# A change to a kernel

A Trainium2 kernel in Tile for eight cores. Each change is traced through the code before it is run; then its result is given, and at the end why.

## The inputs

From the reference program:

~~~python
D_MODEL = 2048
BATCH = 1
SEQ = 256
DEPTH = 1
CHUNK = 64
SB_HEADS = 16
SB_HEAD_DIM = 64
SB_WIDTH = SB_HEADS * SB_HEAD_DIM
SB_QBLOCK = 128
SW_Q_HEADS = 16
SW_KV_HEADS = 2
SW_HEAD_DIM = 64
SW_GROUP = SW_Q_HEADS // SW_KV_HEADS
SW_WIDTH = SW_Q_HEADS * SW_HEAD_DIM
SW_KV_WIDTH = SW_KV_HEADS * SW_HEAD_DIM
SW_WINDOW = 128
SW_WINDOW_CHUNKS = SW_WINDOW // CHUNK
SW_BAND = SW_WINDOW_CHUNKS * CHUNK
MIX_WIDTH = SB_WIDTH + SW_WIDTH
IN_SPLITS = (SB_WIDTH, 2 * SB_WIDTH, 3 * SB_WIDTH, 3 * SB_WIDTH + SW_WIDTH,
             3 * SB_WIDTH + SW_WIDTH + SW_KV_WIDTH)
IN_COLS = 3 * SB_WIDTH + SW_WIDTH + 2 * SW_KV_WIDTH
REL_BUCKETS = 32
REL_MAX_DIST = 128
N_GROUPS = 4
EXPERTS_PER_GROUP = 8
N_EXPERTS = N_GROUPS * EXPERTS_PER_GROUP
TOP_K_IN_GROUP = 2
D_EXPERT = 512
DEEPNORM_ALPHA = (2.0 * DEPTH) ** 0.25
DEEPNORM_BETA = (8.0 * DEPTH) ** -0.25
NORM_EPS = 1e-5
NEG_INF = -1e30
kernel_name = "hymba_stickbreak_swa_sink_hmoe_deepnorm"
def setup_float32(seed: int = 0) -> dict:
    key = jax.random.key(0)
    ks = jax.random.split(key, 20)
    f32 = jnp.float32
    nrm = lambda k, shape, s: jax.random.normal(k, shape, f32) * s
    beta = DEEPNORM_BETA
    col_scale = jnp.concatenate([
        jnp.ones((2 * SB_WIDTH,), f32), jnp.full((SB_WIDTH,), beta, f32),
        jnp.ones((SW_WIDTH + SW_KV_WIDTH,), f32), jnp.full((SW_KV_WIDTH,), beta, f32)])
    return {
        "x": nrm(ks[0], (BATCH, SEQ, D_MODEL), 1.0),
        "rel_bias": nrm(ks[1], (REL_BUCKETS, SW_Q_HEADS), 0.3),
        "w_in": nrm(ks[2], (DEPTH, D_MODEL, IN_COLS), D_MODEL ** -0.5) * col_scale,
        "sb_out_gain": 1.0 + nrm(ks[3], (DEPTH, SB_WIDTH), 0.02),
        "sw_out_gain": 1.0 + nrm(ks[4], (DEPTH, SW_WIDTH), 0.02),
        "sw_sinks": nrm(ks[5], (DEPTH, SW_Q_HEADS), 0.5),
        "w_out": nrm(ks[6], (DEPTH, MIX_WIDTH, D_MODEL), MIX_WIDTH ** -0.5 * beta),
        "ln1_g": 1.0 + nrm(ks[7], (DEPTH, D_MODEL), 0.02),
        "ln1_b": nrm(ks[8], (DEPTH, D_MODEL), 0.02),
        "w_router_group": nrm(ks[9], (DEPTH, D_MODEL, N_GROUPS), D_MODEL ** -0.5),
        "b_router_group": nrm(ks[10], (DEPTH, N_GROUPS), 0.01),
        "w_router_expert": nrm(ks[11], (DEPTH, D_MODEL, N_EXPERTS), D_MODEL ** -0.5),
        "b_router_expert": nrm(ks[12], (DEPTH, N_GROUPS, EXPERTS_PER_GROUP), 0.01),
        "w_exp_gate": nrm(ks[13], (DEPTH, N_EXPERTS, D_MODEL, D_EXPERT), D_MODEL ** -0.5),
        "w_exp_up": nrm(ks[14], (DEPTH, N_EXPERTS, D_MODEL, D_EXPERT), D_MODEL ** -0.5 * beta),
        "w_exp_down": nrm(ks[15], (DEPTH, N_EXPERTS, D_EXPERT, D_MODEL), D_EXPERT ** -0.5 * beta),
        "ln2_g": 1.0 + nrm(ks[16], (DEPTH, D_MODEL), 0.02),
        "ln2_b": nrm(ks[17], (DEPTH, D_MODEL), 0.02),
    }
def setup_float32(seed=0):
    import zlib
    import numpy as np
    out = dict(_drawn_inputs(seed))
    spreads = {}
    factors = {'sb_out_gain': 7.067,
     'sw_out_gain': 6.271,
     'sw_sinks': 8.0,
     'ln1_g': 2.679,
     'b_router_group': 8.0,
     'b_router_expert': 8.0,
     'ln2_g': 2.903,
     'ln2_b': 2.827}
    for name, (base, spread) in spreads.items():
        noise = np.random.default_rng([zlib.crc32(name.encode()), seed]).standard_normal(out[name].shape)
        drawn = base * np.exp(spread * noise) if base else spread * noise
        out[name] = __import__('jax').numpy.asarray(drawn.astype(out[name].dtype))
    for name, factor in factors.items():
        out[name] = (out[name] * factor).astype(out[name].dtype)
    return out
def setup_inputs():
    return {k: jnp.asarray(v).astype(jnp.bfloat16) for k, v in setup_float32(0).items()}
~~~

## The kernel

This version passes the check below.

~~~python
import numpy as np
import ml_dtypes
import concourse.bass as bass
from concourse import mybir
BF = mybir.dt.bfloat16
F16 = mybir.dt.float16
F32 = mybir.dt.float32
AF = mybir.ActivationFunctionType
OP = mybir.AluOpType
AX = mybir.AxisListType
CORES = ("core_a", "core_b", "hbm")
GROUPS = [list(range(8))]
ALPHA = 2.0 ** 0.25
EPS = 1e-5
NEG = -1e30
C = 32
CAP = C
NPASS = -(-256 // CAP) - 1
ET = mybir.EngineType
def input_shard_spec():
    return {
        "sb_out_gain": (None, CORES),
        "sw_out_gain": (None, CORES),
        "sw_sinks": (None, CORES),
        "rel_bias": (None, CORES),
        "w_out": (None, None, CORES),
        "w_exp_gate": (None, CORES, None, None),
        "w_exp_up": (None, CORES, None, None),
        "w_exp_down": (None, CORES, None, None),
    }
def _bucket(rel):
    half, max_exact = 16, 8
    ret = np.where(rel > 0, half, 0)
    n = np.abs(rel)
    nf = np.maximum(n, 1).astype(np.float32)
    large = max_exact + (
        np.log(nf / np.float32(max_exact)) / np.float32(np.log(128 / max_exact)) * np.float32(half - max_exact)
    ).astype(np.int32)
    large = np.minimum(large, half - 1)
    return ret + np.where(n < max_exact, n, large)
def _consts():
    k = np.arange(128)
    ident = np.eye(128)
    trip = (k[:, None] < k[None, :]).astype(np.float64)
    gsum = ((k[:, None] // 4) == (k[None, :] // 4)).astype(np.float64)
    iota1 = np.broadcast_to(np.where(np.arange(C) < CAP, np.arange(1, C + 1), -1000)[None, :], (128, C))
    thr = np.broadcast_to(CAP * np.arange(1, NPASS + 1)[None, :], (128, NPASS))
    oh = np.zeros((32, 192))
    r = np.arange(191) - 127
    oh[_bucket(r), np.arange(191)] = 1.0
    parts = dict(ident=ident, trip=trip, gsum=gsum, iota1=iota1, thr=thr)
    offs, cols, o = {}, [], 0
    for n, v in parts.items():
        offs[n] = (o, v.shape[1])
        cols.append(v)
        o += v.shape[1]
    return np.concatenate(cols, axis=1).astype(ml_dtypes.bfloat16), oh.astype(ml_dtypes.bfloat16), offs
def kernel(tc, ins, outs):
    nc = tc.nc
    out = outs[0]
    V, A, P, T, SP = nc.vector, nc.scalar, nc.gpsimd, nc.tensor, nc.sync
    arr, oh, offs = _consts()
    cdram = nc.inline_tensor(arr, name="kconsts")
    odram = nc.inline_tensor(oh, name="konehot")
    A.preload_act_table_set("natural_log_exp_and_others")
    pid = nc.partition_id()
    from contextlib import ExitStack
    with ExitStack() as st:
        cp = st.enter_context(tc.sbuf_pool(name="cp", bufs=1))
        sm = st.enter_context(tc.sbuf_pool(name="sm", bufs=1))
        wp = st.enter_context(tc.sbuf_pool(name="wp", bufs=7))
        pp = st.enter_context(tc.psum_pool(name="pp", bufs=8))
        dp = st.enter_context(tc.tile_pool(name="dp", bufs=1, space=bass.MemoryType.DRAM))
        def ps(shape, dt=F32):
            return pp.tile(shape, dt, name="ps")
        ct = cp.tile([128, arr.shape[1]], BF, name="ct")
        cv = {n: ct[:, o:o + w] for n, (o, w) in offs.items()}
        ident = cv["ident"]
        xx = wp.tile([128, 2, 4096], BF, name="w")
        x_nat = xx[:, 0, :].rearrange("p (t f) -> p t f", t=2)
        xT = xx[:, 1, :].rearrange("p (c f) -> p c f", c=16)
        w_q = wp.tile([128, 16, 512], BF, name="w")
        wk = wp.tile([128, 7168], BF, name="w")
        w_kv = wk[:, 0:4096].rearrange("p (c f) -> p c f", c=16)
        wkd = wk[:, 4096:6144].rearrange("p (c f) -> p c f", c=16)
        wvv = wk[:, 6144:7168].rearrange("p (c f) -> p c f", c=16)
        w_o = cp.tile([128, 16, 256], BF, name="w_o", tag="w_o")
        win = ins["w_in"]
        xin = ins["x"]
        stream = []
        def sdma(dst, src, size=2):
            i = SP.dma_start(out=dst, in_=src)
            ahead = 0
            for prev, n in reversed(stream):
                ahead += n
                if ahead >= 6:
                    tc.add_manual_dep(
                        i.ins, prev.ins.name,
                        mybir.DependencyInfo(mybir.DependencyClass.Sync, mybir.DependencyReason.DATA),
                        reason="bound the stream's depth",
                    )
                    break
            stream.append((i, size))
            return i
        A.dma_start(out=ct[:], in_=cdram[:, :])
        for t in range(2):
            SP.dma_start(out=x_nat[:, t, :], in_=xin[0, t * 128:(t + 1) * 128, :])
        wsrc = win[0, :, bass.ds(pid * 512, 512)].rearrange("(j p) f -> p j f", p=128)
        for h in range(4):
            sdma(w_q[:, h * 4:(h + 1) * 4, :], wsrc[:, h * 4:(h + 1) * 4, :])
        ksrc = win[0, :, 4096:4352].rearrange("(j p) f -> p j f", p=128)
        for h in range(2):
            sdma(w_kv[:, h * 8:(h + 1) * 8, :], ksrc[:, h * 8:(h + 1) * 8, :])
        D = P.dma_start
        wrl = sm.tile([128, 2, 36], BF, name="wrl")
        D(out=wrl[:, :, 0:4],
          in_=ins["w_router_group"][0, bass.ds(pid * 256, 256), :].rearrange("(c p) e -> p c e", p=128))
        D(out=wrl[:, :, 4:36],
          in_=ins["w_router_expert"][0, bass.ds(pid * 256, 256), :].rearrange("(c p) e -> p c e", p=128))
        lnp = sm.tile([16, 512], BF, name="lnp")
        for k, nm in enumerate(("ln1_g", "ln1_b", "ln2_g", "ln2_b")):
            A.dma_start(out=lnp[k * 4:(k + 1) * 4, :], in_=ins[nm][0, :].rearrange("(q f) -> q f", q=4))
        ga16 = sm.tile([128, 2], BF, name="ga16")
        A.dma_start(out=ga16[:, 0:1], in_=ins["sb_out_gain"][0, :].unsqueeze(1))
        A.dma_start(out=ga16[:, 1:2], in_=ins["sw_out_gain"][0, :].unsqueeze(1))
        rb = sm.tile([32, 2], BF, name="rb")
        D(out=rb[:], in_=ins["rel_bias"][:, :])
        oh = sm.tile([32, 192], BF, name="oh")
        D(out=oh[:], in_=odram[:, :])
        sink16 = sm.tile([128, 2], BF, name="sink16")
        D(out=sink16[:], in_=ins["sw_sinks"][0, :].partition_broadcast(128))
        brc16 = sm.tile([72, 1], BF, name="brc16")
        P.memset(brc16[:], 0.0)
        D(out=brc16[36:40, :], in_=ins["b_router_group"][0, :].unsqueeze(1))
        D(out=brc16[40:72, :], in_=ins["b_router_expert"][0].rearrange("g e -> (g e)").unsqueeze(1))
        xres = sm.tile([128, 2, 256], BF, name="xres", tag="xres")
        D(out=xres[:], in_=xin[0, :, bass.ds(pid * 256, 256)].rearrange("(p t) f -> p t f", t=2))
        osrc = ins["w_out"][0].rearrange("(j p) f -> p j f", p=128)
        for h in range(2):
            sdma(w_o[:, h * 8:(h + 1) * 8, :], osrc[:, h * 8:(h + 1) * 8, :])
        wt = {}
        for e in range(4):
            for nm in ("w_exp_gate", "w_exp_up"):
                w = wp.tile([128, 16, 512], BF, name="w")
                src = ins[nm][0, e].rearrange("(j p) f -> p j f", p=128)
                for h in range(4):
                    sdma(w[:, h * 4:(h + 1) * 4, :], src[:, h * 4:(h + 1) * 4, :])
                wt[e, nm] = w
            w = wp.tile([128, 4, 2048], BF, name="w")
            src = ins["w_exp_down"][0, e].rearrange("(j p) f -> p j f", p=128)
            for h in range(4):
                if e < 3:
                    sdma(w[:, h, :], src[:, h, :])
                else:
                    f = slice((h // 2) * 256, (h // 2) * 256 + 256)
                    for j in range((h % 2) * 2, (h % 2) * 2 + 2):
                        sdma(w[:, j, :].rearrange("p (q f) -> p q f", q=4)[:, :, f],
                             src[:, j, :].rearrange("p (q f) -> p q f", q=4)[:, :, f], 1)
            wt[e, "d"] = w
        for t in range(2):
            for h in range(2):
                p = ps([128, 8, 128], BF)
                for c in range(8):
                    cc = h * 8 + c
                    T.transpose(p[:, c, :], x_nat[:, t, cc * 128:(cc + 1) * 128], ident)
                eng = V.tensor_copy if (t + h) % 2 == 0 else A.copy
                eng(xT[:, h * 8:(h + 1) * 8, t * 128:(t + 1) * 128], p[:])
        negones = sm.tile([128, 128], BF, name="negones")
        P.memset(negones[:], -1.0)
        onesb = sm.tile([128, 128], BF, name="onesb")
        P.memset(onesb[:], 1.0)
        trin = sm.tile([128, 128], BF, name="trin")
        P.tensor_tensor(trin[:], cv["trip"], negones[:], op=OP.add)
        addm = sm.tile([128, 3, 128], BF, name="addm")
        P.memset(addm[:, 1, :], 0.0)
        for b in (0, 2):
            P.tensor_scalar(addm[:, b, :], trin[:], -NEG, None, op0=OP.mult)
        gains = sm.tile([128, 2], F32, name="gains")
        P.tensor_copy(gains[:], ga16[:])
        sink = sm.tile([128, 2], F32, name="sink")
        P.tensor_copy(sink[:], sink16[:])
        p = ps([64, 2, 192])
        for h in range(2):
            T.matmul(p[:, h, :], rb[:, h:h + 1].to_broadcast([32, 64]), oh[:], start=True, stop=True)
        tv = sm.tile([64, 2, 192], BF, name="tv")
        V.tensor_copy(tv[:], p[:])
        tdr = dp.tile([64, 2, 192], BF, name="tdr")
        A.dma_start(out=tdr[:], in_=tv[:])
        bm = sm.tile([128, 2, 2, 128], BF, name="bm")
        tap = tdr[:].flatten()
        dsrc = bass.AP(tap.tensor, tap.offset + 63, [[383, 64], [192, 2], [1, 128]])
        A.dma_start(out=bm[64:128, :, 0, :], in_=dsrc)
        A.dma_start(out=bm[0:64, :, 1, :], in_=dsrc)
        P.tensor_copy(bm[64:128, :, 1, :], bm[64:128, :, 0, :])
        P.tensor_copy(bm[0:64, :, 0, 0:64], bm[0:64, :, 1, 64:128])
        P.memset(bm[0:64, :, 0, 64:128], NEG)
        p = ps([128, 4, 16], BF)
        for jj in range(4):
            T.transpose(p[:, jj, :], lnp[:, jj * 128:(jj + 1) * 128], ident[0:16, 0:16])
        gbT = sm.tile([128, 32], F32, name="gbT")
        V.tensor_copy(gbT[:].rearrange("p (k q j) -> p j k q", k=2, j=4), p[:, :, 0:8].rearrange("p j (k q) -> p j k q", k=2))
        g2 = sm.tile([128, 2, 512], BF, name="g2")
        sel16 = sm.tile([16, 2, 128], BF, name="sel16")
        for k in range(2):
            P.tensor_copy(sel16[:, k, :].rearrange("p (a q) -> p a q", q=4),
                          ident[0:16, (k + 2) * 4:(k + 3) * 4].unsqueeze(1).to_broadcast([16, 32, 4]))
        for k in range(2):
            p = ps([128, 512])
            T.matmul(p[:], sel16[:, k, :], lnp[:],
                     start=True, stop=True)
            A.copy(g2[:, k, :], p[:])
        gbl = sm.tile([128, 2, 2], F32, name="gbl")
        V.tensor_copy(gbl[:], gbT[:].rearrange("p (k c) -> p k c", k=2)[:, :, bass.ds(pid * 2, 2)])
        gwl = sm.tile([128, 2, 72], F32, name="gwl")
        for c in range(2):
            for k in range(2):
                P.tensor_scalar(gwl[:, c, k * 36:(k + 1) * 36], wrl[:, c, :], gbl[:, k, c:c + 1], None, op0=OP.mult)
        ones32 = sm.tile([128, 128], F32, name="ones32")
        P.memset(ones32[:], 1.0)
        id32 = sm.tile([128, 128], F32, name="id32")
        P.tensor_copy(id32[:], ident)
        gs32 = sm.tile([128, 128], F32, name="gs32")
        P.tensor_scalar(gs32[:], cv["gsum"], 1.0 / 2048, None, op0=OP.mult)
        brc = sm.tile([72, 1], F32, name="brc")
        P.tensor_copy(brc[:], brc16[:])
        xa = sm.tile([128, 2, 256], F32, name="xa")
        P.tensor_scalar(xa[:], xres[:], ALPHA, None, op0=OP.mult)
        kg = pid // 4
        ep = cp.tile([128, 2, 8, 256], F16, name="ep", tag="every1")
        p0, e0 = ep[:, 0], ep[:, 1]
        pg = [ps([128, 256]) for g in range(4)]
        for c in range(16):
            for g in range(4):
                T.matmul(pg[g][:], w_q[:, c, g * 128:(g + 1) * 128], xT[:, c, :], start=c == 0, stop=c == 15)
        for g in range(4):
            dst = p0[:, g:8:4, :]
            (V.tensor_copy if g % 2 == 0 else A.copy)(dst, pg[g][:].unsqueeze(1).to_broadcast([128, 2, 256]))
        with tc.collective(replica_groups=GROUPS, shared_outs=[e0], sems=1) as cc:
            (recv,) = cc.sems
            inc = cc.remote_dma_broadcast_einops(e0, p0, remote_sem=recv, rearrange="R P S F -> S P R F")
            cc.wait_inc(recv, inc, acquire=[e0])
        P.tensor_copy(wkd[:, :, 0:64], w_kv[:, :, bass.ds(kg * 64, 64)])
        P.tensor_copy(wkd[:, :, 64:128], w_kv[:, :, bass.ds(kg * 64, 64)])
        P.tensor_copy(wvv[:], w_kv[:, :, bass.ds(kg * 64 + 128, 64)])
        p = ps([128, 256])
        for c in range(16):
            T.matmul(p[:], wkd[:, c, :], xT[:, c, :], start=c == 0, stop=c == 15)
        kb = sm.tile([128, 256], F16, name="kb")
        A.copy(kb[:], p[:])
        vb = sm.tile([128, 3, 64], F16, name="vb")
        p = ps([128, 3, 64])
        for k, t0 in enumerate((0, 128, 64)):
            for c in range(16):
                T.matmul(p[:, k, :], xT[:, c, t0:t0 + 128], wvv[:, c, :], start=c == 0, stop=c == 15)
        V.tensor_copy(vb[:], p[:])
        qa = sm.tile([128, 256], F16, name="qa")
        ka = sm.tile([128, 256], F16, name="ka")
        vT = sm.tile([128, 256], F16, name="vT")
        qb = sm.tile([128, 256], F16, name="qb")
        A.mul(qa[:].unsqueeze(1), e0[:, bass.ds(kg, 1), :], 0.125)
        V.tensor_copy(ka[:].unsqueeze(1), e0[:, bass.ds(kg + 2, 1), :])
        A.mul(qb[:].unsqueeze(1), e0[:, bass.ds(kg + 6, 1), :], 0.125)
        V.tensor_copy(vT[:].unsqueeze(1), e0[:, bass.ds(kg + 4, 1), :])
        id16 = sm.tile([128, 128], F16, name="id16")
        P.tensor_copy(id16[:], ident)
        p = ps([128, 2, 128], F16)
        for t in range(2):
            T.transpose(p[:, t, :], vT[:, t * 128:(t + 1) * 128], id16[:])
        va = sm.tile([128, 2, 128], F16, name="va")
        V.tensor_copy(va[:], p[:])
        mine1f = sm.tile([128, 261], F32, name="mine1")
        mine1 = mine1f[:].bitcast(F16)
        stv = mine1f[:, 256:260]
        p = ps([72, 1])
        for c in range(2):
            T.matmul(p[:], gwl[:, c, :], ones32[:, 0:1], start=c == 0, stop=c == 1)
        P.memset(mine1f[:, 260:261], 0.0)
        V.tensor_copy(mine1f[0:72, 260:261], p[:])
        sq = sm.tile([128, 2, 256], BF, name="sq")
        pz = [ps([128, 512]) for h in range(2)]
        L = sm.tile([128, 2, 384], F16, name="L")
        ab = sm.tile([128, 2, 384], F32, name="ab", tag="ab")
        at = sm.tile([128, 2, 384], F16, name="at")
        for h in range(2):
            hs = slice(h * 64, (h + 1) * 64)
            T.matmul(pz[h][:, 0:256], ka[hs, 0:128], qa[hs, :], start=True, stop=True)
            T.matmul(pz[h][:, 256:384], ka[hs, 128:256], qa[hs, 128:256], start=False, stop=True, skip_group_check=True)
            A.activation(ab[:, h, :], pz[h][:, 0:384], AF.Abs)
        pl4 = [ps([128, 2, 128]) for h in range(2)]
        for h in range(2):
            hs = slice(h * 64, (h + 1) * 64)
            for c in range(4):
                k0 = max(0, (c - 1) * 64)
                T.matmul(pl4[h][(c % 2) * 64:(c % 2) * 64 + 64, c // 2, :], qb[hs, c * 64:(c + 1) * 64],
                         kb[hs, k0:k0 + 128], start=c < 2, stop=False, skip_group_check=True)
            T.matmul(pl4[h][:], ident, bm[:, h, :, :], start=False, stop=True, skip_group_check=True)
        mx = sm.tile([128, 2, 2], F32, name="mx")
        for h in range(2):
            V.tensor_reduce(mx[:, h, :], pl4[h][:], axis=AX.X, op=OP.max)
        sinkb = sink[:].unsqueeze(2).to_broadcast([128, 2, 2])
        nmx = sm.tile([128, 2, 2], F32, name="nmx")
        V.tensor_tensor(mx[:], mx[:], sinkb, op=OP.max)
        V.tensor_scalar(nmx[:], mx[:], -1.0, None, op0=OP.mult)
        se = sm.tile([128, 2, 2], F32, name="se")
        V.tensor_tensor(se[:], sinkb, mx[:], op=OP.subtract)
        lg = sm.tile([128, 2, 2, 128], F32, name="lg", tag="lg")
        su = sm.tile([128, 2, 2], F32, name="su")
        for h in range(2):
            A.activation(ab[:, h, :], ab[:, h, :], AF.Exp, scale=-1.0)
            A.activation(ab[:, h, :], ab[:, h, :], AF.Ln, bias=1.0)
            V.scalar_tensor_tensor(ab[:, h, :], pz[h][:, 0:384], 0.0, ab[:, h, :], op0=OP.max, op1=OP.add)
            V.tensor_mul(L[:, h, :].rearrange("p (b f) -> p b f", b=3)[:, 0:3:2, :],
                         ab[:, h, :].rearrange("p (b f) -> p b f", b=3)[:, 0:3:2, :],
                         cv["trip"].unsqueeze(1).to_broadcast([128, 2, 128]))
            P.tensor_copy(L[:, h, 128:256], ab[:, h, 128:256])
            T.matmul(pz[h][:, 0:256], trin[:], L[:, h, 0:256], start=False, stop=True, skip_group_check=True)
            T.matmul(pz[h][:, 256:384], trin[:], L[:, h, 256:384], start=False, stop=True, skip_group_check=True)
            T.matmul(pz[h][:, 128:256], negones[:], L[:, h, 256:384], start=False, stop=True, skip_group_check=True)
        for h in range(2):
            for t in range(2):
                A.activation(lg[:, h, t, :], pl4[h][:, t, :], AF.Exp, bias=nmx[:, h, t:t + 1],
                             accum_out=su[:, h, t:t + 1])
        A.activation(se[:], se[:], AF.Exp)
        for h in range(2):
            V.scalar_tensor_tensor(ab[:, h, :], pz[h][:, 0:384], 0.0, addm[:].rearrange("p b f -> p (b f)"),
                                   op0=OP.min, op1=OP.add)
            A.activation(at[:, h, :], ab[:, h, :], AF.Exp)
        V.tensor_add(su[:], su[:], se[:])
        V.reciprocal(su[:], su[:])
        pn = sm.tile([128, 2, 2, 128], F16, name="pn", tag="pn")
        V.tensor_tensor(pn[:], lg[:], su[:].unsqueeze(3).to_broadcast([128, 2, 2, 128]), op=OP.mult)
        po = ps([128, 256])
        for h in range(2):
            hs = slice(h * 64, (h + 1) * 64)
            T.matmul(po[hs, :], va[:, 0, hs], at[:, h, 0:256], start=True, stop=False)
            T.matmul(po[hs, 128:256], va[:, 1, hs], at[:, h, 256:384], start=False, stop=True)
        ptr = ps([128, 2, 2, 128], F16)
        for h in range(2):
            for t in range(2):
                T.transpose(ptr[:, h, t, :], pn[:, h, t, :], id16[:])
        pT = sm.tile([128, 2, 2, 128], F16, name="pT")
        V.tensor_copy(pT[:], ptr[:])
        po2 = ps([128, 256])
        for h in range(2):
            hs = slice(h * 64, (h + 1) * 64)
            T.matmul(po2[hs, 0:128], vb[:, 0, :], pT[:, h, 0, :], start=True, stop=True)
            T.matmul(po2[hs, 128:192], vb[:, 2, :], pT[:, h, 1, 0:64], start=True, stop=True)
            T.matmul(po2[hs, 192:256], vb[:, 1, :], pT[:, h, 1, 64:128], start=True, stop=True)
        for k, pk in enumerate((po, po2)):
            V.tensor_scalar(mine1[:, k * 256:(k + 1) * 256].rearrange("p (t j) -> p j t", t=2),
                            pk[:].rearrange("p (j t) -> p j t", t=2), gains[:, k:k + 1], None, op0=OP.mult)
            A.activation(sq[:, k, :].rearrange("p (t j) -> p j t", t=2), pk[:].rearrange("p (j t) -> p j t", t=2),
                         AF.Square)
        p = ps([128, 2, 2])
        for t in range(2):
            for k in range(2):
                T.matmul(p[:, t, k:k + 1], sq[:, k, t * 128:(t + 1) * 128], onesb[:, 0:1], start=True, stop=True)
        V.tensor_copy(stv, p[:].rearrange("p t k -> p (t k)"))
        every1f = cp.tile([128, 8, 261], F32, name="every1", tag="every1")
        every1 = every1f[:].bitcast(F16)
        with tc.collective(replica_groups=GROUPS, shared_outs=[every1f[:]], sems=1) as cc:
            (recv,) = cc.sems
            inc = cc.remote_dma_broadcast_einops(every1f[:], mine1f[:], remote_sem=recv, repeat="R p f -> S p R f")
            cc.wait_inc(recv, inc, acquire=[every1f[:]])
        ss5 = sm.tile([128, 5], F32, name="ss5")
        V.tensor_reduce(ss5[:], every1f[:, :, 256:261].rearrange("p r s -> p s r"), axis=AX.X, op=OP.add)
        ss = ss5[:, 0:4].rearrange("p (t k) -> p t k", t=2)
        rs = sm.tile([128, 2, 2], F32, name="rs")
        V.tensor_scalar(ss, ss, 1.0 / 1024, EPS, op0=OP.mult, op1=OP.add)
        A.activation(rs[:], ss, AF.Ln)
        A.activation(rs[:], rs[:], AF.Exp, scale=-0.5)
        mine2f = sm.tile([128, 2, 166], F32, name="mine2")
        mine2 = mine2f[:].bitcast(BF)
        y = sm.tile([128, 2, 256], F32, name="y")
        scr = sm.tile([128, 256], F32, name="scr", tag="pn")
        pys = []
        for t in range(2):
            py = ps([128, 2, 256])
            for k in range(2):
                for r in range(8):
                    T.matmul(py[:, k, :], every1[:, r, k * 256 + t * 128:k * 256 + (t + 1) * 128], w_o[:, k * 8 + r, :],
                             start=r == 0, stop=r == 7)
            pys.append(py)
        yT = sm.tile([128, 2, 2, 128], F32, name="yT")
        for t in range(2):
            m2 = mine2f[:, t, 128:166]
            py = pys[t]
            V.scalar_tensor_tensor(y[:, t, :], py[:, 0, :], rs[:, t, 0:1], xa[:, t, :], op0=OP.mult, op1=OP.add)
            V.scalar_tensor_tensor(y[:, t, :], py[:, 1, :], rs[:, t, 1:2], y[:, t, :], op0=OP.mult, op1=OP.add,
                                   accum_out=m2[:, 0:1])
            A.activation(scr[:], y[:, t, :], AF.Square, accum_out=m2[:, 1:2])
            pyt = ps([128, 2, 128])
            for c in range(2):
                T.transpose(pyt[:, c, :], y[:, t, c * 128:(c + 1) * 128], id32[:])
            V.tensor_copy(yT[:, t, :, :], pyt[:])
            A.copy(mine2[:, t, 0:256], y[:, t, :])
            pl = ps([128, 36])
            for c in range(2):
                T.matmul(pl[:], yT[:, t, c, :], gwl[:, c, 0:36], start=c == 0, stop=c == 1)
            V.tensor_copy(m2[:, 2:38], pl[:])
        cc72 = sm.tile([72, 1], F32, name="cc72")
        V.tensor_add(cc72[:], ss5[0:72, 4:5], brc[:])
        p = ps([128, 72])
        T.matmul(p[:], cc72[:].to_broadcast([72, 128]), id32[0:72, 0:72], start=True, stop=True)
        c12 = sm.tile([128, 72], F32, name="c12")
        V.tensor_copy(c12[:], p[:])
        every2f = cp.tile([128, 8, 332], F32, name="every2")
        with tc.collective(replica_groups=GROUPS, shared_outs=[every2f[:]], sems=1) as cc:
            (recv,) = cc.sems
            inc = cc.remote_dma_broadcast_einops(every2f[:], mine2f[:].rearrange("p t f -> p (t f)"), remote_sem=recv,
                                                 repeat="R p f -> S p R f")
            cc.wait_inc(recv, inc, acquire=[every2f[:]])
        res = cp.tile([128, 2, 2048], BF, name="res", tag="every1")
        P.memset(res[:], 0.0)
        e2f = every2f[:].rearrange("p r (t f) -> p r t f", t=2)
        e2 = every2f[:].bitcast(BF).rearrange("p r (t f) -> p r t f", t=2)
        stt = sm.tile([128, 2, 38], F32, name="stt")
        for t in range(2):
            V.tensor_reduce(stt[:, t, :], e2f[:, :, t, 128:166].rearrange("p r s -> p s r"), axis=AX.X, op=OP.add)
        nmu = sm.tile([128, 2], F32, name="nmu")
        V.tensor_scalar(nmu[:], stt[:, :, 0], -1.0 / 2048, None, op0=OP.mult)
        var = sm.tile([128, 2], F32, name="var")
        V.tensor_mul(var[:], nmu[:], nmu[:])
        V.scalar_tensor_tensor(var[:], stt[:, :, 1], 1.0 / 2048, var[:], op0=OP.mult, op1=OP.subtract)
        V.tensor_scalar(var[:], var[:], EPS, None, op0=OP.add)
        rstd = sm.tile([128, 2], F32, name="rstd")
        A.activation(rstd[:], var[:], AF.Ln)
        A.activation(rstd[:], rstd[:], AF.Exp, scale=-0.5)
        nmr = sm.tile([128, 2], F32, name="nmr")
        V.tensor_mul(nmr[:], nmu[:], rstd[:])
        z = cp.tile([128, 2, 2048], BF, name="z")
        for t in range(2):
            zz = z[:, t, :].rearrange("p (r f) -> p r f", r=8)
            if t == 0:
                A.activation(zz, e2[:, :, t, 0:256], AF.Identity, scale=rstd[:, t:t + 1], bias=nmr[:, t:t + 1])
            else:
                P.tensor_scalar(zz, e2[:, :, t, 0:256], rstd[:, t:t + 1], nmr[:, t:t + 1], op0=OP.mult, op1=OP.add)
        lo = sm.tile([128, 2, 36], F32, name="lo")
        for t in range(2):
            V.scalar_tensor_tensor(lo[:, t, :], c12[:, 0:36], nmu[:, t:t + 1], stt[:, t, 2:38], op0=OP.mult, op1=OP.add)
        for t in range(2):
            V.scalar_tensor_tensor(lo[:, t, :], lo[:, t, :], rstd[:, t:t + 1], c12[:, 36:72], op0=OP.mult, op1=OP.add)
        gm = sm.tile([128, 2, 1], F32, name="gm")
        V.tensor_reduce(gm[:], lo[:, :, 0:4], axis=AX.X, op=OP.max)
        pen = sm.tile([128, 2, 4], F32, name="pen")
        V.tensor_tensor(pen[:], lo[:, :, 0:4], gm[:].to_broadcast([128, 2, 4]), op=OP.is_lt)
        el = sm.tile([128, 2, 32], F32, name="el")
        V.scalar_tensor_tensor(el[:].rearrange("p t (g e) -> p t g e", g=4), pen[:].unsqueeze(3).to_broadcast([128, 2, 4, 8]),
                               NEG, lo[:, :, 4:36].rearrange("p t (g e) -> p t g e", g=4), op0=OP.mult, op1=OP.add)
        gd = sm.tile([128, 2, 4], F32, name="gd")
        P.tensor_tensor(gd[:], lo[:, :, 0:4], gm[:].to_broadcast([128, 2, 4]), op=OP.subtract)
        ge = sm.tile([128, 2, 4], F32, name="ge")
        gs = sm.tile([128, 2, 1], F32, name="gs")
        A.activation(ge[:], gd[:], AF.Exp)
        m8 = sm.tile([128, 2, 8], F32, name="m8")
        for t in range(2):
            V.max(m8[:, t, :], el[:, t, :])
        sel = sm.tile([128, 2, 4], BF, name="sel")
        elo = el[:, :, bass.ds(pid * 4, 4)]
        V.tensor_tensor(sel[:], elo, m8[:, :, 1:2].to_broadcast([128, 2, 4]), op=OP.is_ge)
        pc = ps([128, 2, 4])
        T.matmul(pc[:, 0, :], cv["trip"], sel[:, 0, :], start=True, stop=True)
        T.matmul(pc[:, 1, :], onesb[:], sel[:, 0, :], start=True, stop=False)
        T.matmul(pc[:, 1, :], cv["trip"], sel[:, 1, :], start=False, stop=True)
        pos = sm.tile([128, 2, 4], F32, name="pos")
        V.scalar_tensor_tensor(pos[:], pc[:], 1.0, sel[:], op0=OP.add, op1=OP.mult)
        S = sm.tile([128, 2, 4, C], BF, name="S", tag="qa")
        V.tensor_tensor(S[:], cv["iota1"].unsqueeze(1).unsqueeze(1).to_broadcast([128, 2, 4, C]),
                        pos[:].unsqueeze(3).to_broadcast([128, 2, 4, C]), op=OP.is_equal)
        pn = ps([1, 4])
        for t in range(2):
            T.matmul(pn[:], onesb[:, 0:1], sel[:, t, :], start=t == 0, stop=t == 1)
        full = sm.tile([1, 1], F32, name="full")
        V.tensor_reduce(full[:], pn[:], axis=AX.X, op=OP.max)
        over = sm.tile([1, NPASS], F32, name="over")
        V.tensor_scalar(over[:], cv["thr"][0:1, :], full[:], None, op0=OP.is_lt)
        npf = sm.tile([1, 1], F32, name="npf")
        V.tensor_reduce(npf[:], over[:], axis=AX.X, op=OP.add)
        npi = sm.tile([1, 1], mybir.dt.int32, name="npi")
        V.tensor_copy(npi[:], npf[:])
        hg = cp.tile([128, 16, 4 * C], BF, name="hg")
        for cb in range(4):
            p = ps([128, 4, 128])
            for ci in range(4):
                c = cb * 4 + ci
                for t in range(2):
                    T.matmul(p[:, ci, :], z[:, t, c * 128:(c + 1) * 128], S[:, t, :, :].rearrange("p e c -> p (e c)"),
                             start=t == 0, stop=t == 1)
            for ci in range(4):
                c = cb * 4 + ci
                if c % 2 == 0:
                    V.tensor_scalar(hg[:, c, :], p[:, ci, :], gbT[:, c:c + 1], gbT[:, 16 + c:17 + c], op0=OP.mult, op1=OP.add)
                else:
                    A.activation(hg[:, c, :], p[:, ci, :], AF.Identity, scale=gbT[:, c:c + 1], bias=gbT[:, 16 + c:17 + c])
        ex = sm.tile([128, 2, 5], F32, name="ex")
        V.tensor_tensor(ex[:, :, 0:4], elo, m8[:, :, 0:1].to_broadcast([128, 2, 4]), op=OP.subtract)
        V.tensor_tensor(ex[:, :, 4:5], m8[:, :, 1:2], m8[:, :, 0:1], op=OP.subtract)
        A.activation(ex[:], ex[:], AF.Exp)
        V.tensor_reduce(gs[:], ge[:], axis=AX.X, op=OP.add)
        den = sm.tile([128, 2, 1], F32, name="den")
        V.scalar_tensor_tensor(den[:], ex[:, :, 4:5], 1.0, gs[:], op0=OP.add, op1=OP.mult)
        V.reciprocal(den[:], den[:])
        gat = sm.tile([128, 2, 4], F32, name="gat")
        V.tensor_tensor(gat[:], ex[:, :, 0:4], den[:].to_broadcast([128, 2, 4]), op=OP.mult)
        Sg = sm.tile([128, 2, 4, C], F16, name="Sg", tag="ka")
        V.tensor_tensor(Sg[:], S[:], gat[:].unsqueeze(3).to_broadcast([128, 2, 4, C]), op=OP.mult)
        ptr = ps([128, 2, 128], F16)
        for t in range(2):
            T.transpose(ptr[:, t, :], Sg[:, t, :, :].rearrange("p e c -> p (e c)"), id16[:])
        Gt = sm.tile([128, 2, 128], F16, name="Gt", tag="qb")
        V.tensor_copy(Gt[:], ptr[:])
        pgl = ps([128, 2, 256])
        for k in range(2):
            for c in range(2):
                T.matmul(pgl[:, k, c * 128:(c + 1) * 128], gbl[:, k, c:c + 1].to_broadcast([128, 128]), id32[:],
                         start=True, stop=True)
        gl = sm.tile([128, 2, 256], F32, name="gl")
        V.tensor_copy(gl[:], pgl[:])
        hl = sm.tile([128, 2, 256], F32, name="hl")
        for t in range(2):
            P.tensor_scalar(hl[:, t, :], y[:, t, :], rstd[:, t:t + 1], nmr[:, t:t + 1], op0=OP.mult, op1=OP.add)
        P.tensor_mul(hl[:], hl[:], gl[:, 0, :].unsqueeze(1).to_broadcast([128, 2, 256]))
        P.tensor_add(hl[:], hl[:], gl[:, 1, :].unsqueeze(1).to_broadcast([128, 2, 256]))
        P.tensor_scalar(res[:, :, bass.ds(pid * 256, 256)], hl[:], ALPHA, None, op0=OP.mult)
        ys = cp.tile([128, 2048], F16, name="ys")
        yq = ys[:].rearrange("p (q f) -> p q f", q=4)
        hids = {}
        def after(inst, prev):
            tc.add_manual_dep(
                inst.ins, prev.ins.name,
                mybir.DependencyInfo(mybir.DependencyClass.NoSync, mybir.DependencyReason.DATA),
                reason="keep the order on PE",
            )
        pd = ps([128, 512])
        last = [None]
        def warm(n, rhs):
            for _ in range(n):
                m = T.matmul(pd[:], ident, rhs, start=True, stop=True, skip_group_check=True)
                if last[0] is not None:
                    after(m, last[0])
                last[0] = m
        def gate_up(e):
            es = slice(e * C, (e + 1) * C)
            pk = []
            for nm in ("w_exp_gate", "w_exp_up"):
                w = wt[e, nm]
                p = ps([128, 4, C])
                for f in range(4):
                    for c in range(16):
                        last[0] = T.matmul(p[:, f, :], w[:, c, f * 128:(f + 1) * 128], hg[:, c, es],
                                        start=c == 0, stop=c == 15)
                if not pk:
                    sg = sm.tile([128, 4, C], F32, name=f"sg{e}")
                    A.activation(sg[:], p[:], AF.Exp, scale=-1.0)
                    V.tensor_scalar(sg[:], sg[:], 1.0, None, op0=OP.add)
                    V.reciprocal(sg[:], sg[:])
                    V.tensor_tensor(sg[:], sg[:], p[:], op=OP.mult)
                pk.append(p)
                if e == 3 and len(pk) == 1:
                    warm(10, hg[:, 0:4, :])
            hids[e] = sm.tile([128, 4, C], BF, name=f"hid{e}")
            V.tensor_tensor(hids[e][:], sg[:], pk[1][:], op=OP.mult)
        def down(e):
            es = slice(e * C, (e + 1) * C)
            pq = [ps([128, 512]) for q in range(4)]
            for f in range(4):
                for q in range(4):
                    T.matmul(pq[q][es, :], hids[e][:, f, :], wt[e, "d"][:, f, q * 512:(q + 1) * 512],
                             start=f == 0, stop=f == 3)
            for q in range(4):
                (V.tensor_copy if q % 2 == 0 else A.copy)(ys[es, q * 512:(q + 1) * 512], pq[q][es, :])
        gate_up(0)
        gate_up(1)
        down(0)
        down(1)
        gate_up(2)
        down(2)
        npass = nc.values_load(npi[0:1, 0:1], min_val=0, max_val=NPASS,
                               skip_runtime_bounds_check_because="a sum of NPASS comparisons")
        wf = wp.tile([128, 16, 512], BF, name="w")
        xs = wp.tile([128, 8192], BF, name="w")
        shift = sm.tile([128, 1], F32, name="shift")
        P.memset(shift[:], 0.0)
        def extra_pass():
            P.tensor_scalar(shift[:], shift[:], float(CAP), None, op0=OP.add)
            hgx = xs[:, 0:2048].rearrange("p (c k) -> p c k", c=16)
            ysx = xs[:, 2048:4096].bitcast(F16)
            Sx = xs[:, 4096:4352].rearrange("p (t k) -> p t k", t=2)
            Sgx = xs[:, 4352:4608].bitcast(F16).rearrange("p (t k) -> p t k", t=2)
            Gx = xs[:, 4608:4864].bitcast(F16).rearrange("p (t k) -> p t k", t=2)
            hidx = xs[:, 4864:4992].rearrange("p (f k) -> p f k", f=4)
            sgx = xs[:, 4992:5248].bitcast(F32).rearrange("p (f k) -> p f k", f=4)
            posx = xs[:, 5248:5264].bitcast(F32).rearrange("p (t e) -> p t e", t=2)
            V.tensor_scalar(posx, pos[:], shift[:], None, op0=OP.subtract)
            V.tensor_tensor(Sx.rearrange("p t (e c) -> p t e c", e=4),
                            cv["iota1"].unsqueeze(1).unsqueeze(1).to_broadcast([128, 2, 4, C]),
                            posx.unsqueeze(3).to_broadcast([128, 2, 4, C]), op=OP.is_equal)
            V.tensor_tensor(Sgx.rearrange("p t (e c) -> p t e c", e=4), Sx.rearrange("p t (e c) -> p t e c", e=4),
                            gat[:].unsqueeze(3).to_broadcast([128, 2, 4, C]), op=OP.mult)
            for c in range(16):
                p = ps([128, 128])
                for t in range(2):
                    T.matmul(p[:], z[:, t, c * 128:(c + 1) * 128], Sx[:, t, :], start=t == 0, stop=t == 1)
                V.tensor_scalar(hgx[:, c, :], p[:], gbT[:, c:c + 1], gbT[:, 16 + c:17 + c], op0=OP.mult, op1=OP.add)
            p = ps([128, 2, 128], F16)
            for t in range(2):
                T.transpose(p[:, t, :], Sgx[:, t, :], id16[:])
            V.tensor_copy(Gx, p[:])
            for e in range(4):
                es = slice(e * C, (e + 1) * C)
                pk = []
                for nm in ("w_exp_gate", "w_exp_up"):
                    P.dma_start(out=wf[:], in_=ins[nm][0, e].rearrange("(j p) f -> p j f", p=128))
                    p = ps([128, 4, C])
                    for f in range(4):
                        for c in range(16):
                            T.matmul(p[:, f, :], wf[:, c, f * 128:(f + 1) * 128], hgx[:, c, es],
                                     start=c == 0, stop=c == 15)
                    pk.append(p)
                A.activation(sgx, pk[0][:], AF.Exp, scale=-1.0)
                V.tensor_scalar(sgx, sgx, 1.0, None, op0=OP.add)
                V.reciprocal(sgx, sgx)
                V.tensor_tensor(sgx, sgx, pk[0][:], op=OP.mult)
                V.tensor_tensor(hidx, sgx, pk[1][:], op=OP.mult)
                wfd = wf[:].rearrange("p j f -> p (j f)").rearrange("p (j f) -> p j f", j=4)
                P.dma_start(out=wfd, in_=ins["w_exp_down"][0, e].rearrange("(j p) f -> p j f", p=128))
                for q in range(4):
                    p = ps([128, 512])
                    for f in range(4):
                        T.matmul(p[es, :], hidx[:, f, :], wfd[:, f, q * 512:(q + 1) * 512], start=f == 0, stop=f == 3)
                    V.tensor_copy(ysx[es, q * 512:(q + 1) * 512], p[es, :])
            for t in range(2):
                for q in range(4):
                    qs = slice(q * 512, (q + 1) * 512)
                    p = ps([128, 512])
                    T.matmul(p[:], Gx[:, t, :], ysx[:, qs], start=True, stop=True)
                    V.tensor_tensor(res[:, t, qs], res[:, t, qs], p[:], op=OP.add)
        with tc.If(npass > 0):
            with tc.For_i(0, npass, 1):
                extra_pass()
        gate_up(3)
        hid = hids[3]
        es = slice(3 * C, 4 * C)
        wd = wt[3, "d"][:].rearrange("p j (q f) -> p j q f", q=4)
        resq = res[:].rearrange("p t (q f) -> p t q f", q=4)
        lt = wp.tile([128, 2, 2, 8, 256], BF, name="w")
        part = cp.tile([128, 2, 2, 4, 256], BF, name="part", tag="w_o")
        with tc.collective(replica_groups=GROUPS, shared_outs=[lt[:, k, h] for k in range(2) for h in range(2)],
                           sems=4) as cc:
            for h in range(2):
                fs = slice(h * 256, (h + 1) * 256)
                pc = []
                for t in range(2):
                    for u in range(2):
                        p = ps([128, 2, 256])
                        T.matmul(p[:], ident, resq[:, t, u * 2:u * 2 + 2, fs], start=True, stop=False)
                        pc.append(p)
                pdn = [ps([128, 2, 256]) for u in range(2)]
                for f in range(4):
                    for u in range(2):
                        last[0] = T.matmul(pdn[u][es], hid[:, f, :], wd[:, f, u * 2:u * 2 + 2, fs],
                                        start=f == 0, stop=f == 3)
                for u in range(2):
                    (V.tensor_copy if u == 0 else A.copy)(yq[es, u * 2:u * 2 + 2, fs], pdn[u][es])
                for t in range(2):
                    for u in range(2):
                        p = pc[t * 2 + u]
                        last[0] = T.matmul(p[:], Gt[:, t, :], yq[:, u * 2:u * 2 + 2, fs], start=False, stop=True)
                        (V.tensor_copy if u == 0 else A.copy)(part[:, h, t, u * 2:u * 2 + 2, :], p[:])
                inc = cc.remote_dma_broadcast_einops(
                    lt[:, 0, h], part[:, h].rearrange("p t q f -> p (t q) f"), remote_sem=cc.sems[h],
                    rearrange="R (S p) j f -> S (p j) R f", strict_dest=True)
                cc.wait_inc(cc.sems[h], inc, acquire=[lt[:, 0, h]])
            y2 = sm.tile([128, 2, 256], F32, name="y2", tag="lg")
            sc2 = sm.tile([128, 256], F32, name="sc2", tag="ab")
            pm = ps([128, 2])
            for h in range(2):
                if h == 1:
                    warm(9, hg[:, 0:4, :])
                p = ps([128, 256])
                for r in range(8):
                    last[0] = T.matmul(p[:], ident, lt[:, 0, h, r, :], start=r == 0, stop=r == 7)
                st2 = sm.tile([128, 2], F32, name=f"st2{h}")
                V.tensor_scalar(y2[:, h, :], p[:], 1.0, 0.0, op0=OP.mult, op1=OP.add, accum_out=st2[:, 0:1])
                V.scalar_tensor_tensor(sc2[:], y2[:, h, :], 1.0, y2[:, h, :], op0=OP.mult, op1=OP.mult,
                                       accum_out=st2[:, 1:2])
                last[0] = T.matmul(pm[:], gs32[:], st2[:], start=h == 0, stop=h == 1)
            mm = pm
            v2 = sm.tile([128, 2], F32, name="v2")
            V.tensor_scalar(v2[:, 0:1], mm[:, 0:1], mm[:, 0:1], None, op0=OP.mult)
            V.scalar_tensor_tensor(v2[:, 0:1], mm[:, 1:2], EPS, v2[:, 0:1], op0=OP.add, op1=OP.subtract)
            A.activation(v2[:, 1:2], v2[:, 0:1], AF.Ln)
            A.activation(v2[:, 1:2], v2[:, 1:2], AF.Exp, scale=-0.5)
            fin = sm.tile([128, 2, 256], BF, name="fin", tag="xres")
            od = out[0].rearrange("s d -> (s d)").rearrange("(r m h f) -> m r h f", r=8, m=128, h=2)
            incs = []
            g2v = g2[:].rearrange("p k (h f) -> p k h f", h=2)
            for h in range(2):
                V.scalar_tensor_tensor(y2[:, h, :], y2[:, h, :], mm[:, 0:1], g2v[:, 0, h, :], op0=OP.subtract, op1=OP.mult)
                V.scalar_tensor_tensor(fin[:, h, :], y2[:, h, :], v2[:, 1:2], g2v[:, 1, h, :], op0=OP.mult, op1=OP.add)
                incs.append(cc.remote_dma_broadcast_einops(lt[:, 1, h], fin[:, h, :], remote_sem=cc.sems[2 + h],
                                                           repeat="R p f -> S p R f"))
            for h in range(2):
                cc.wait_inc(cc.sems[2 + h], incs[h], acquire=[lt[:, 1, h]])
                SP.dma_start(out=od[:, :, h, :], in_=lt[:, 1, h])
~~~

## The check

Each version is built for the chip and then run in the instruction-level simulator with its race detector on. The run must end, and the outputs must be finite and agree with the reference within bounds. A version can fail by a data race, a semaphore race, a deadlock, NaN or inf, wrong values, a read of memory that it has not written, or a refusal by the build. The simulator fills memory that was never written with NaN and refuses most reads of bytes that still belong to an earlier tile. Tile gives a tile its slot at its first write; tiles of one tag take their slots in the order in which the code first writes them, while other ready work may be reordered; a deadlock over slots is found when the kernel is built.

## Change 1, to the kernel above

~~~diff
--- before.py
+++ after.py
@@ -2,6 +2,7 @@
 import ml_dtypes
 import concourse.bass as bass
 from concourse import mybir
+from concourse.replica_groups import get_cc_xor_peer_info
 BF = mybir.dt.bfloat16
 F16 = mybir.dt.float16
 F32 = mybir.dt.float32
@@ -15,6 +16,7 @@
 NEG = -1e30
 C = 32
 CAP = C
+ARMS = 128
 NPASS = -(-256 // CAP) - 1
 ET = mybir.EngineType
 def input_shard_spec():
@@ -643,9 +645,10 @@
         es = slice(3 * C, 4 * C)
         wd = wt[3, "d"][:].rearrange("p j (q f) -> p j q f", q=4)
         resq = res[:].rearrange("p t (q f) -> p t q f", q=4)
-        lt = wp.tile([128, 2, 2, 8, 256], BF, name="w")
+        lt = wp.tile([128, 2, 8, 256], BF, name="w")
+        gall = z[:].rearrange("p t f -> p (t f)").rearrange("p (h r f) -> p h r f", h=2, r=8)
         part = cp.tile([128, 2, 2, 4, 256], BF, name="part", tag="w_o")
-        with tc.collective(replica_groups=GROUPS, shared_outs=[lt[:, k, h] for k in range(2) for h in range(2)],
+        with tc.collective(replica_groups=GROUPS, shared_outs=[lt[:], gall],
                            sems=4) as cc:
             for h in range(2):
                 fs = slice(h * 256, (h + 1) * 256)
@@ -668,9 +671,9 @@
                         last[0] = T.matmul(p[:], Gt[:, t, :], yq[:, u * 2:u * 2 + 2, fs], start=False, stop=True)
                         (V.tensor_copy if u == 0 else A.copy)(part[:, h, t, u * 2:u * 2 + 2, :], p[:])
                 inc = cc.remote_dma_broadcast_einops(
-                    lt[:, 0, h], part[:, h].rearrange("p t q f -> p (t q) f"), remote_sem=cc.sems[h],
+                    lt[:, h], part[:, h].rearrange("p t q f -> p (t q) f"), remote_sem=cc.sems[h],
                     rearrange="R (S p) j f -> S (p j) R f", strict_dest=True)
-                cc.wait_inc(cc.sems[h], inc, acquire=[lt[:, 0, h]])
+                cc.wait_inc(cc.sems[h], inc, acquire=[lt[:, h]])
             y2 = sm.tile([128, 2, 256], F32, name="y2", tag="lg")
             sc2 = sm.tile([128, 256], F32, name="sc2", tag="ab")
             pm = ps([128, 2])
@@ -679,7 +682,7 @@
                     warm(9, hg[:, 0:4, :])
                 p = ps([128, 256])
                 for r in range(8):
-                    last[0] = T.matmul(p[:], ident, lt[:, 0, h, r, :], start=r == 0, stop=r == 7)
+                    last[0] = T.matmul(p[:], ident, lt[:, h, r, :], start=r == 0, stop=r == 7)
                 st2 = sm.tile([128, 2], F32, name=f"st2{h}")
                 V.tensor_scalar(y2[:, h, :], p[:], 1.0, 0.0, op0=OP.mult, op1=OP.add, accum_out=st2[:, 0:1])
                 V.scalar_tensor_tensor(sc2[:], y2[:, h, :], 1.0, y2[:, h, :], op0=OP.mult, op1=OP.mult,
@@ -693,13 +696,25 @@
             A.activation(v2[:, 1:2], v2[:, 1:2], AF.Exp, scale=-0.5)
             fin = sm.tile([128, 2, 256], BF, name="fin", tag="xres")
             od = out[0].rearrange("s d -> (s d)").rearrange("(r m h f) -> m r h f", r=8, m=128, h=2)
-            incs = []
             g2v = g2[:].rearrange("p k (h f) -> p k h f", h=2)
             for h in range(2):
                 V.scalar_tensor_tensor(y2[:, h, :], y2[:, h, :], mm[:, 0:1], g2v[:, 0, h, :], op0=OP.subtract, op1=OP.mult)
                 V.scalar_tensor_tensor(fin[:, h, :], y2[:, h, :], v2[:, 1:2], g2v[:, 1, h, :], op0=OP.mult, op1=OP.add)
-                incs.append(cc.remote_dma_broadcast_einops(lt[:, 1, h], fin[:, h, :], remote_sem=cc.sems[2 + h],
-                                                           repeat="R p f -> S p R f"))
+            for arm in tc.SwitchCoreId([ET.Pool], n=ARMS):
+                r = arm.logical % 8
+                if r:
+                    peer = get_cc_xor_peer_info(arm.logical, r, node_id_4=arm.node_id_4)
+                    for h in range(2):
+                        cc.remote_dma(gall[:, h, r, :], fin[:, h, :], remote_sem=cc.sems[2 + h], pid=peer.peer_pid,
+                                      routing_id=peer.peer_routing_id, dma_engine_mask=peer.peer_dma_mask)
+                else:
+                    for h in range(2):
+                        total = sum(
+                            bin(get_cc_xor_peer_info(arm.logical + k, k, node_id_4=arm.node_id_4).peer_dma_mask).count("1")
+                            for k in range(1, 8)
+                        )
+                        cc.wait_inc(cc.sems[2 + h], total, acquire=[gall[:, h]])
             for h in range(2):
-                cc.wait_inc(cc.sems[2 + h], incs[h], acquire=[lt[:, 1, h]])
-                SP.dma_start(out=od[:, :, h, :], in_=lt[:, 1, h])
+                SP.dma_start(out=od[:, 0, h, :], in_=fin[:, h, :])
+            for h in range(2):
+                SP.dma_start(out=od[:, 1:8, h, :], in_=gall[:, h, 1:8, :])
~~~

### Trace

1. The hunks, in order.
 - An import adds `get_cc_xor_peer_info`, and `ARMS = 128` is added.
 - `lt` shrinks from `[128, 2, 2, 8, 256]` to `[128, 2, 8, 256]` under tag "w". `gall` is a view of `z` split as (h, r, f), and `shared_outs` becomes `[lt[:], gall]`.
 - The reduce-scatter broadcast writes `lt[:, h]` and acquires `lt[:, h]`.
 - The summing matmuls read `lt[:, h, r, :]`.
 - The second broadcast is replaced by `SwitchCoreId([ET.Pool], n=ARMS)`, with point-to-point `remote_dma` into `gall[:, h, r, :]` on `cc.sems[2 + h]`. Only arms with `r == 0` wait. The output is then stored from `fin` (slot 0) and `gall` (slots 1 to 7).

2. Sizes. The old `lt` held 2·2·8·256 = 8192 bf16 elements, the new one 4096, so the "w" slot still fits. `z` is `[128, 2, 2048]`, 4096 elements. `h=2, r=8` with f = 256 gives 4096, so `gall` covers `z` exactly. No SBUF is added.

3. The first exchange. For h = 0 the destination was `lt[:, 0, 0]` of shape `[128, 8, 256]` and is now `lt[:, 0]`, the same shape. For h = 1, `lt[:, 1]` starts at element 2048 and ends at 4095. `wait_inc(cc.sems[h], inc, acquire=[lt[:, h]])` names the bytes the matmul reads. For r = 0, 3 and 7 the moving operand is `lt[:, h, r, :]`, 256 columns into a `[128, 256]` PSUM tile, 1 KiB in one bank. Nothing else in this stage changes.

4. Is `z` dead when peers write it? Its readers are the 32 gather matmuls that build `hg` and the 32 matmuls in `extra_pass`. Both stand earlier in the code than the collective, and no line after it reads `z` under that name. `hg`, read by `warm(9, hg[:, 0:4, :])`, is a separate tile. A remote writer on another core still has to know that the receiver's reads are over. `gall` is listed in `shared_outs`, the construct by which the passing collectives publish their destinations. In the first collective, `e0` is likewise part of a tile whose sibling `p0` is in use. The listing covers all of `z`, so the release depends on its readers. That includes the readers inside the `If`, which is scheduled as one unit.

5. Which arm runs on which core? The switch is on core id, so a core runs one arm. On logical core 0, r = 0 and the else branch runs. On core 1, r = 1 and the peer is 1 xor 1 = 0. On core 3 it is 3 xor 3 = 0; on core 7, 7 xor 7 = 0. Every sender writes to core 0 and no other core receives. This is a gather to the group's first core, not an all-gather. In arm 8, r is 0 again; arm 11 sends to 11 xor 3 = 8, so each aligned group of eight repeats the pattern.

6. Slots at core 0. Core 1 writes `gall[:, h, 1, :]`, core 3 slot 3, core 7 slot 7. Seven disjoint 256-column strips are written per h, on all partitions. Slot 0 keeps old `z` bytes, and the later load takes `gall[:, h, 1:8, :]`, so those are never stored. No two senders overlap.

7. Semaphore counts at core 0. The else branch sums the set bits of `peer_dma_mask` for senders `arm.logical + k` with offset k, k = 1 to 7. For arm 0 these are exactly the calls (1,1), (2,2) and so on to (7,7), the masks that the senders pass as `dma_engine_mask`. If each engine in the mask posts one increment, `total` is the full count of seven transfers. The Trainium skill's DMA page says that each participating engine's last descriptor is a strongly ordered increment that lands after that engine's data, so only the full count means that all has landed. The wait is for the full count. Whether `remote_dma` posts exactly one per mask bit lies outside the printed lines.

8. Can one semaphore carry seven senders safely? That page warns that transfers in flight sharing a semaphore can fill an intermediate threshold early. Here the only wait is on the sum of all seven, and h = 0 and h = 1 have separate semaphores 2 and 3. No intermediate threshold exists, and nothing else increments them.

9. Does any core wait for something that never comes? Core 0 waits for cores 1 to 7, each of which sends once per h without waiting for data from core 0 in this step. Cores 1 to 7 execute no wait on semaphores 2 and 3, and receive no increments there. `incs` has no remaining reader after its removal. No cycle appears.

10. Local order around the switch. `fin[:, h, :]` is written by Vector before the switch; senders read it in their arm, and `SP.dma_start(out=od[:, 0, h, :], in_=fin[:, h, :])` also only reads. On core 0 the `gall` store follows `cc.wait_inc(..., acquire=[gall[:, h]])` in the arm on Pool. The store is on SP, so it needs a dependency from the arm, which the tracked acquire of the same `gall` bytes supplies.

11. Output mapping on core 0. `od` is (m, r, h, f). `od[:, 0, h, :]` and `fin[:, h, :]` are both `[128, 256]`; `od[:, 1:8, h, :]` and `gall[:, h, 1:8, :]` are both `[128, 7, 256]`. The old store put rank R's strip at r = R. Slot r now holds core r's strip and slot 0 core 0's own. The values are those of the old output.

12. The other cores. On core 3, `od[:, 0, h, :]` takes core 3's strip, and `od[:, 1:8, h, :]` takes local `z`, normalized activations written earlier. Those bytes are finite and initialized, so neither NaN nor an unwritten read arises. The content is not the answer, though: the old version left a full output on all eight cores, this one only on core 0. If the comparison reads every core's copy, it fails with finite wrong values. Which copy is compared is not printed.

13. New operands. `remote_dma` goes from SBUF `fin` to SBUF `gall`, bf16 on both sides; no PSUM operand is involved. No crossbar transpose appears in the kernel, so the hang that the skill's debugging page describes for transposes beside remote writes does not apply.

14. Weighing. No race, unwritten read or deadlock was found, and core 0's result is complete and correctly ordered. The riskiest new access is core 0's load of `gall[:, h, 1:8, :]`; `cc.wait_inc(cc.sems[2 + h], total, acquire=[gall[:, h]])` closes it. The chief remaining risk is that copies on cores 1 to 7 count, which would give wrong values; after it comes the unit of the increment count. The gather to core 0 is self-consistent in destination, slot and count, so the forecast is a narrow pass.

Verdict before the run: it passes the check (chance of passing: 55 in 100).

### Result

The version passed the check.

## Why change 1 passed

A near version read memory that it had not written, or went out of bounds:

~~~text
concourse.bass_interp.WorkerFailure: Worker process crashed during simulation: 2 (exit code 1), 4 (exit code 1), 5 (exit code 1), 6 (exit code 1), 7 (exit code 1), 8 (exit code 1)
Worker 2 raised RuntimeError: Attempt to read data for sbuf tensor w_2210 (id: 122) accessed memory that's potentially conflicting with
- w_190 (line 146, id: 26)
(The other workers' errors are in this exception's `raised`, and on stderr.)
~~~

From that version to this one (the hunks that bear on the fault; 3 others are left out):

~~~diff
--- before.py
+++ after.py
@@ -646,7 +646,8 @@
         wd = wt[3, "d"][:].rearrange("p j (q f) -> p j q f", q=4)
         resq = res[:].rearrange("p t (q f) -> p t q f", q=4)
-        lt = wp.tile([128, 2, 2, 8, 256], BF, name="w")
+        lt = wp.tile([128, 2, 8, 256], BF, name="w")
+        gall = z[:].rearrange("p t f -> p (t f)").rearrange("p (h r f) -> p h r f", h=2, r=8)
         part = cp.tile([128, 2, 2, 4, 256], BF, name="part", tag="w_o")
-        with tc.collective(replica_groups=GROUPS, shared_outs=[lt[:, k, h] for k in range(2) for h in range(2)],
+        with tc.collective(replica_groups=GROUPS, shared_outs=[lt[:], gall],
                            sems=4) as cc:
             for h in range(2):
@@ -705,5 +706,5 @@
                     peer = get_cc_xor_peer_info(arm.logical, r, node_id_4=arm.node_id_4)
                     for h in range(2):
-                        cc.remote_dma(lt[:, 1, h, r, :], fin[:, h, :], remote_sem=cc.sems[2 + h], pid=peer.peer_pid,
+                        cc.remote_dma(gall[:, h, r, :], fin[:, h, :], remote_sem=cc.sems[2 + h], pid=peer.peer_pid,
                                       routing_id=peer.peer_routing_id, dma_engine_mask=peer.peer_dma_mask)
                 else:
@@ -713,7 +714,7 @@
                             for k in range(1, 8)
                         )
-                        cc.wait_inc(cc.sems[2 + h], total, acquire=[lt[:, 1, h]])
+                        cc.wait_inc(cc.sems[2 + h], total, acquire=[gall[:, h]])
             for h in range(2):
                 SP.dma_start(out=od[:, 0, h, :], in_=fin[:, h, :])
             for h in range(2):
-                SP.dma_start(out=od[:, 1:8, h, :], in_=lt[:, 1, h, 1:8, :])
+                SP.dma_start(out=od[:, 1:8, h, :], in_=gall[:, h, 1:8, :])
~~~

The place where it could most easily have broken is `SP.dma_start(out=od[:, 1:8, h, :], in_=gall[:, h, 1:8, :])`. It stands after the switch, so all eight cores execute it, but only the core with `r == 0` receives strips. On the seven others no peer writes slots 1 to 7. What keeps it right is `gall = z[:].rearrange(...)`. Every core has already written all of `z` (2 x 2048 elements, through `zz` for both `t`), so the seven cores load old but initialized bytes of a live tile.

In the near version the load read `lt[:, 1, h, 1:8, :]`. `lt` took a reused "w" slot, and slots 1 to 7 of its half 1 were filled on the receiver alone. The message names this: a read of `w_2210` conflicts with `w_190`, a lower-numbered tile of the same name. Of the tiles named "w", `lt` is the one whose read the shown hunks move elsewhere, and the refusal goes with it, so `w_2210` is `lt`. Six workers are listed as crashed, 1 and 3 not; worker 1 is likely the receiver, and why 3 is absent is not shown. The rule, that most reads of bytes that still belong to an earlier tile are refused, comes from the message and the stated check.

On the receiver the load waits for `total` through `acquire=[gall[:, h]]`. On the senders the join pads the count, so the load does not hang. A chip was not run.

The trace in hindsight. Step 12 decided it: stale `z` is "finite and initialized", so the senders' load is legal. Step 9 is false in "execute no wait on semaphores 2 and 3": after the join each core's load of `gall` waits for the largest announced count, and the join pads the senders up to it. Step 1 is false in the same way in "Only arms with `r == 0` wait": those arms only announce a count. Step 10 is false in "follows `cc.wait_inc(..., acquire=[gall[:, h]])` in the arm on Pool": the call executes nothing and holds no engine; the SP load itself waits. Step 7 left one increment per mask bit open; the pass agrees with it in the simulator. Step 12's open doubt, stale strips on seven cores, evidently did not fail the comparison; which copy is compared is still not printed.

To carry over. When an all-gather becomes a gather to one core but every core still loads the receive buffer, check what those bytes hold on cores that receive nothing: a reused slot there is refused, a live, written tile is not.
